# A change to a kernel

A Trainium2 kernel in Tile. Each change is traced through the code before it is run; then its result is given, and at the end why.

## The inputs

From the reference program:

~~~python
D_MODEL = 1024
BATCH = 1
SEQ = 1024
DEPTH = 2
N_MIXERS = 4
N_PER_MIXER = tuple((DEPTH - m + N_MIXERS - 1) // N_MIXERS for m in range(N_MIXERS))
PLE_DIM = 256
ROPE_THETA = 10000.0
EPS = 1e-6
Q_BLOCK = 128
D_FF = (-((-8 * D_MODEL) // 3) + 255) // 256 * 256
GLA_HEADS = 4
GLA_DK = D_MODEL // 2
GLA_DV = D_MODEL
GLA_HK = GLA_DK // GLA_HEADS
GLA_HV = GLA_DV // GLA_HEADS
GLA_RANK = 16
GLA_TAU = 16.0
GLA_CHUNK = 64
GLA_IN = 2 * GLA_DK + 2 * GLA_DV + 2 * GLA_RANK
DIFF_HEAD_DIM = 64
DIFF_HEADS = D_MODEL // (2 * DIFF_HEAD_DIM)
DIFF_IN = 3 * D_MODEL
SSD_D_INNER = 2 * D_MODEL
SSD_HEAD_DIM = 64
SSD_HEADS = SSD_D_INNER // SSD_HEAD_DIM
SSD_GROUPS = 8
SSD_STATE = 128
SSD_CONV = 5
SSD_CHUNK = 128
SSD_CONV_DIM = SSD_D_INNER + 2 * SSD_GROUPS * SSD_STATE
SSD_IN = SSD_D_INNER + SSD_CONV_DIM + 2 * SSD_HEADS
DIL_PAIRS = ((128, 1), (512, 4), (2048, 16))
DIL_GROUPS = len(DIL_PAIRS)
DIL_HEADS = 16
DIL_HEAD_DIM = 64
DIL_IN = 3 * DIL_GROUPS * DIL_WIDTH
~~~

The reference program's inputs, by name, type and shape:

~~~text
x: float32 [1, 1024, 1024]
p: float32 [2, 1, 1024, 256]
norm_mix: float32 [2, 1024]
norm_ffn: float32 [2, 1024]
ffn_w_in: float32 [2, 1024, 5632]
ffn_w_out: float32 [2, 2816, 1024]
ple_norm: float32 [2, 1024]
ple_w_gate: float32 [2, 1024, 1024]
ple_w_proj: float32 [2, 256, 1024]
gla_w_in: float32 [1, 1024, 3104]
gla_w_gate_f: float32 [1, 16, 512]
gla_b_gate_f: float32 [1, 512]
gla_w_gate_b: float32 [1, 16, 512]
gla_b_gate_b: float32 [1, 512]
gla_g_out: float32 [1, 256]
gla_w_out: float32 [1, 1024, 1024]
diff_w_in: float32 [1, 1024, 3072]
diff_g_q: float32 [1, 2, 64]
diff_g_k: float32 [1, 2, 64]
diff_lam_q1: float32 [1, 64]
diff_lam_k1: float32 [1, 64]
diff_lam_q2: float32 [1, 64]
diff_lam_k2: float32 [1, 64]
diff_g_sub: float32 [1, 128]
diff_w_out: float32 [1, 1024, 1024]
ssd_w_in: float32 [0, 1024, 6208]
ssd_conv_w: float32 [0, 5, 4096]
ssd_conv_b: float32 [0, 4096]
ssd_dt_bias_f: float32 [0, 32]
ssd_a_log_f: float32 [0, 32]
ssd_dt_bias_b: float32 [0, 32]
ssd_a_log_b: float32 [0, 32]
ssd_d: float32 [0, 32]
ssd_g_norm: float32 [0, 2048]
ssd_w_out: float32 [0, 2048, 1024]
dil_w_in: float32 [0, 1024, 9216]
dil_g_q: float32 [0, 3, 64]
dil_g_k: float32 [0, 3, 64]
dil_w_out: float32 [0, 1024, 1024]
~~~

## The kernel

This version passes the check below.

~~~python
import itertools
import math
from contextlib import ExitStack
import concourse.bass as bass
import concourse.tile as tile
from concourse import mybir
from concourse._compat import with_exitstack
F32 = mybir.dt.float32
F32R = mybir.dt.float32r
U32 = mybir.dt.uint32
AF = mybir.ActivationFunctionType
ALU = mybir.AluOpType
AX = mybir.AxisListType
PSUM = bass.MemoryType.PSUM
DRAM = bass.MemoryType.DRAM
P = 128
S = 1024
D = 1024
KT = D // P
NT = S // P
DFF = 2816
NJ = DFF // P
NG = NJ // 2
EPS = 1e-6
GH = 4
GDV = 256
CH = 64
NC = S // CH
TAU = 16.0
Q_SCALE = 128 ** -0.5
PACE = 3.1
DH = 8
LAMBDA_INIT = 0.8 - 0.6 * math.exp(-0.3)
ATT_SCALE = 64 ** -0.5
ALL = slice(None)
def f32(ap):
    return ap.bitcast(F32)
def sl(i, n=P):
    return slice(i * n, (i + 1) * n)
def both(pair, *idx):
    return pair[0][idx], pair[1][idx]
@with_exitstack
def kernel_body(
    ctx: ExitStack,
    tc: tile.TileContext,
    x, p, norm_mix, norm_ffn, ffn_w_in, ffn_w_out, ple_norm, ple_w_gate, ple_w_proj,
    gla_w_in, gla_w_gate_f, gla_b_gate_f, gla_w_gate_b, gla_b_gate_b, gla_g_out, gla_w_out,
    diff_w_in, diff_g_q, diff_g_k, diff_lam_q1, diff_lam_k1, diff_lam_q2, diff_lam_k2,
    diff_g_sub, diff_w_out,
    c_ident, c_mask, c_rope,
    out,
    dbg=None,
):
    nc = tc.nc
    x = x[0]
    out = out[0]
    const = ctx.enter_context(tc.tile_pool(name="const", bufs=1))
    praw = ctx.enter_context(tc.tile_pool(name="praw", bufs=4))
    pw = ctx.enter_context(tc.tile_pool(name="pw", bufs=6))
    ph = ctx.enter_context(tc.tile_pool(name="ph", bufs=8))
    tiny = ctx.enter_context(tc.tile_pool(name="tiny", bufs=4))
    psA = ctx.enter_context(tc.tile_pool(name="psA", bufs=2, space=PSUM))
    psB = ctx.enter_context(tc.tile_pool(name="psB", bufs=4, space=PSUM))
    dram = ctx.enter_context(tc.tile_pool(name="dram", bufs=1, space=DRAM))
    ident = const.tile([P, P], F32, name="ident")
    nc.sync.dma_start(ident, c_ident)
    identr = const.tile([P, P], F32R, name="identr")
    nc.vector.tensor_copy(identr, ident)
    mhalf = const.tile([P, 8], F32, name="mhalf")
    nc.vector.memset(mhalf, -0.5)
    def ptA(name):
        return psA.tile([P, 2, 512], F32, tag="A", name=name)
    def ptB(name):
        return psB.tile([P, 512], F32, tag="B", name=name)
    def ht(name, shape=None):
        return ph.tile([P] + (shape or [D]), F32, tag="h", name=name)
    def rawt(name, shape=None):
        return praw.tile([P] + (shape or [D]), F32, tag="raw", name=name)
    def open_pool(name, side="left"):
        return tc.alloc_tile_pool(name=name, bufs=1, side=side, reuse_waits="tile")
    def hi_lo(src, hi, lo, lo_eng=None):
        nc.scalar.copy(hi, src)
        (lo_eng or nc.vector).tensor_tensor(lo, src, f32(hi), ALU.subtract)
    def load_w(fill, shape, name, pool=None, tag="w", bufs=6, lo_eng=None):
        raw = rawt(name + "_raw", shape)
        for dst, src in fill(raw):
            nc.sync.dma_start(dst, src)
        hi = (pool or pw).tile([P] + shape, F32R, tag=tag, name=name + "_hi", bufs=bufs)
        lo = (pool or pw).tile([P] + shape, F32R, tag=tag, name=name + "_lo", bufs=bufs)
        hi_lo(raw, hi, lo, lo_eng or nc.gpsimd)
        return hi, lo
    def w_cols(w, k0, nk, c0, ncol):
        return w[k0 * P:(k0 + nk) * P, c0:c0 + ncol].rearrange("(k p) f -> p k f", p=P)
    def load_cols(w, k0, nk, c0, ncol, name):
        return load_w(lambda r: [(r, w_cols(w, k0, nk, c0, ncol))], [nk, ncol], name)
    def mm3(ps, lhs, rhs, start, stop):
        (lh, ll), (rh, rl) = lhs, rhs
        nc.tensor.matmul(ps, lh, rl, start=start, stop=False)
        nc.tensor.matmul(ps, ll, rh, start=False, stop=False)
        nc.tensor.matmul(ps, lh, rh, start=False, stop=stop)
    def rstd_of(ss, n, scale, name):
        r = tiny.tile([P, n], F32, tag=f"rstd{n}", name=name)
        nc.gpsimd.tensor_scalar(r, ss, scale, EPS, ALU.mult, ALU.add)
        nc.gpsimd.tensor_tensor(r, r, mhalf[:, :n], op=ALU.pow)
        return r
    def load_g(row, name):
        g = const.tile([P, D], F32, tag="grow", name=name)
        nc.sync.dma_start(g, row.partition_broadcast(P))
        return g
    def transpose_t(xn, hi, lo, name):
        for j in range(2):
            ps = ptB(f"{name}_tp{j}").rearrange("p (k t) -> p k t", t=P)
            for i in range(4):
                nc.tensor.transpose(ps[:, i, :], xn[:, sl(j * 4 + i)], ident)
            hi_lo(ps, hi[:, sl(j, 4), :], lo[:, sl(j, 4), :])
    def norm_t(h, g, hilo, name):
        xn = rawt(name + "_xn")
        ss = tiny.tile([P, 1], F32, tag="ss", name=name + "_ss")
        nc.scalar.activation(xn, h, AF.Square, accum_out=ss)
        r = rstd_of(ss, 1, 1.0 / D, name + "_r")
        nc.vector.scalar_tensor_tensor(xn, h, r, g, ALU.mult, ALU.mult)
        transpose_t(xn, hilo[0], hilo[1], name)
    def half_tiles(pool, half, name):
        return tuple(pool.tile([P, KT, 512], F32R, tag=f"x{half}{i}", name=f"{name}{half}{i}") for i in range(2))
    def hx_t(hx, t):
        return both(hx[t // 4], ALL, ALL, sl(t % 4))
    def hx_kt(hx, k, t):
        return both(hx[t // 4], ALL, k, sl(t % 4))
    def hx_k(hx, k, half):
        return both(hx[half], ALL, k)
    def dump(i, h):
        if dbg is not None:
            for t in range(NT):
                nc.sync.dma_start(dbg[i, sl(t), :], h[t])
    def gla(hx, hx_pool, norm_half):
        w_in, w_out = gla_w_in[0], gla_w_out[0]
        pool = open_pool("gla")
        mf = pool.tile([P, P], F32, name="mf")
        nc.sync.dma_start(mf, c_mask)
        reset = pool.tile([P, 512], F32, name="reset")
        nc.vector.memset(reset, 1.0)
        nc.vector.memset(reset.rearrange("p (c i) -> p c i", i=P)[:, :, 0:1], 0.0)
        scores = pool.tile([P, NT, P], F32, name="scores")
        ob = pool.tile([P, NT, GDV], F32, name="ob")
        wg = pool.tile([64, 512], F32, name="wg")
        nc.gpsimd.memset(wg, 0.0)
        nc.sync.dma_start(wg[0:16, :], gla_w_gate_f[0])
        nc.sync.dma_start(wg[32:48, :], gla_w_gate_b[0])
        bg = const.tile([P, 2, GH], F32, name="bg")
        nc.sync.dma_start(bg[:, 0, :], gla_b_gate_f[0].rearrange("(h p) -> p h", p=P))
        nc.sync.dma_start(bg[:, 1, :], gla_b_gate_b[0].rearrange("(h p) -> p h", p=P))
        gout = pool.tile([P, GDV], F32, name="gout")
        nc.sync.dma_start(gout, gla_g_out[0].partition_broadcast(P))
        rs = const.tile([P, GH, NT], F32, name="rs")
        o_dram = dram.tile([S, D], F32, name="o_dram")
        r_dram = dram.tile([S, D], F32, name="r_dram")
        zT = pool.tile([64, S], F32, name="zT")
        zraw = rawt("wz_raw", [KT, 64])
        nc.vector.memset(zraw, 0.0)
        for i in range(2):
            nc.sync.dma_start(zraw[:, :, 32 * i:32 * i + 16], w_cols(w_in, 0, KT, 3072 + 16 * i, 16))
        wz = tuple(pw.tile([P, KT, 64], F32R, tag="w", name=f"wz{i}") for i in range(2))
        hi_lo(zraw, wz[0], wz[1], nc.gpsimd)
        for half in range(2):
            norm_half(half)
            ps = ptB(f"z{half}")
            for k in range(KT):
                mm3(ps[:64, :], both(wz, ALL, k), hx_k(hx, k, half), k == 0, k == KT - 1)
            nc.scalar.copy(zT[:, sl(half, 512)], ps[:64, :])
        qT, kT, vt, gate = {}, {}, {}, {}
        class W:
            def __init__(self, c0, ncol, name):
                self.c0, self.ncol, self.name = c0, ncol, name
                self.nk = 1024 // ncol
                self.raw, self.pair = {}, {}
            def load(self):
                for i in range(KT // self.nk):
                    self.raw[i] = rawt(f"{self.name}_raw{i}", [self.nk, self.ncol])
                    nc.sync.dma_start(self.raw[i], w_cols(w_in, i * self.nk, self.nk, self.c0, self.ncol))
            def split(self, i):
                pair = tuple(pw.tile([P, self.nk, self.ncol], F32R, tag="w", name=f"{self.name}_{i}{j}") for j in range(2))
                raw = self.raw.pop(i)
                nc.scalar.copy(pair[0], raw)
                for c in (sl(0, self.nk // 2), sl(1, self.nk // 2)):
                    nc.gpsimd.tensor_tensor(pair[1][:, c], raw[:, c], f32(pair[0][:, c]), ALU.subtract)
                self.pair[i] = pair
            def parts(self):
                return range(KT // self.nk)
            def at(self, k):
                return both(self.pair[k // self.nk], ALL, k % self.nk)
        def trans_proj(w, dst, key, nm):
            t = ht(nm + "T", [2, 512])
            dst[key] = t.rearrange("p a b -> p (a b)")
            ps = ptA(nm + "ps")
            for half in range(2):
                for k in range(KT):
                    mm3(ps[:, half, :], w.at(k), hx_k(hx, k, half), k == 0, k == KT - 1)
                    yield 0.65
            nc.scalar.copy(t, ps)
        def tok_proj(w, emit, nm):
            for g in range(NT - 2, -1, -2):
                ps = ptA(nm + f"ps{g}").rearrange("p a (b f) -> p (a b) f", f=GDV)
                for i in (1, 0):
                    for k in range(KT):
                        mm3(ps[:, i, :], hx_kt(hx, k, g + i), w.at(k), k == 0, k == KT - 1)
                        if k % 2:
                            yield 0.65
                emit(g, ps[:, 0:2, :])
        def v_out(h):
            def emit(t, ps):
                v = pool.tile([P, 2, GDV], F32, tag="v", name=f"v{h}_{t}", bufs=7)
                nc.scalar.copy(v, ps)
                vt[h, t], vt[h, t + 1] = v[:, 0, :], v[:, 1, :]
            return emit
        def r_out(h):
            def emit(t, ps):
                r = pool.tile([P, 2, GDV], F32, tag="r", name=f"r{h}_{t}", bufs=2)
                nc.scalar.copy(r, ps)
                nc.sync.dma_start(r_dram[t * P:(t + 2) * P, sl(h, GDV)].rearrange("(b p) f -> p b f", p=P), r)
            return emit
        def jobs(names):
            offs = {"q": (0, P), "k": (512, P), "v": (1024, GDV), "r": (2048, GDV)}
            ws = [W(offs[n][0] + h * offs[n][1], offs[n][1], f"w{n}{h}") for n, h in names]
            ws[0].load()
            for i in ws[0].parts():
                ws[0].split(i)
            for j, (n, h) in enumerate(names):
                w = ws[j]
                nxt = ws[j + 1] if j + 1 < len(ws) else None
                if n in "qk":
                    gen = trans_proj(w, qT if n == "q" else kT, h, f"{n}{h}")
                else:
                    gen = tok_proj(w, (v_out if n == "v" else r_out)(h), f"{n}{h}")
                todo = []
                if nxt:
                    nxt.load()
                    todo = list(nxt.parts())
                    free = 6 - 2 * len(list(w.parts()))
                    early, todo = todo[:free // 2], todo[free // 2:]
                else:
                    early = []
                total = 32 if n in "vr" else 16
                for c, cost in enumerate(gen):
                    if early and c >= 2:
                        nxt.split(early.pop(0))
                    yield cost
                for i in early + todo:
                    nxt.split(i)
        def gates(h, d):
            B = ht(f"B{h}_{d}")
            bias = bg[:, d, h:h + 1]
            r32 = slice(32 * d, 32 * d + 32)
            tmps = []
            for half in range(2):
                ps = ptB(f"gps{h}{d}{half}")
                nc.tensor.matmul(ps, wg[r32, sl(h)], zT[r32, sl(half, 512)], start=True, stop=True)
                tmp = rawt(f"gt{h}{d}{half}", [2, 512])
                tmps.append(tmp)
                nc.scalar.activation(tmp[:, 0, :], ps, AF.Abs, bias=bias)
                nc.vector.tensor_scalar(tmp[:, 1, :], ps, bias, 0.0, ALU.add, ALU.min)
                nc.scalar.activation(tmp[:, 0, :], tmp[:, 0, :], AF.Exp, scale=-1.0)
                yield
            for tmp in tmps:
                nc.scalar.activation(tmp[:, 0, :], tmp[:, 0, :], AF.Ln, bias=1.0)
            yield
            for tmp in tmps:
                nc.gpsimd.tensor_tensor(tmp[:, 1, :], tmp[:, 1, :], tmp[:, 0, :], ALU.subtract)
            yield
            for half, tmp in enumerate(tmps):
                la = tmp[:, 1, :]
                Bh = B[:, sl(half, 512)]
                if d == 0:
                    nc.vector.tensor_tensor_scan(Bh, reset, la, 0.0, ALU.mult, ALU.add)
                else:
                    nc.vector.tensor_tensor_scan(Bh[:, ::-1], reset, la[:, ::-1], 0.0, ALU.mult, ALU.add)
            yield
            Bt = B.rearrange("p (t i) -> p t i", i=P)
            one = lambda i: Bt[:, :, i:i + 1].rearrange("p t i -> p (t i)")
            mid, end = one(CH - 1 + d), one(P - 1 if d == 0 else 0)
            m = pool.tile([P, 3, NT], F32, tag="mid", name=f"mid{h}_{d}", bufs=4)
            nc.gpsimd.tensor_scalar(m[:, 0, :], mid, 1.0 / TAU, None, ALU.mult)
            nc.gpsimd.tensor_scalar(m[:, 1, :], mid, -1.0 / TAU, None, ALU.mult)
            nc.gpsimd.tensor_tensor(m[:, 2, :], end, mid, ALU.subtract)
            a, nxt = (slice(0, NT - 1), slice(1, NT))[::1 - 2 * d]
            nc.gpsimd.tensor_tensor(m[:, 2, a], m[:, 2, a], mid[:, nxt], ALU.add)
            yield
            nc.scalar.activation(m[:, 2, :], m[:, 2, :], AF.Exp, scale=1.0 / TAU)
            gate[h, d] = (B, m)
        st = {}
        cur = {}
        def prep(h, d, t):
            B, m = gate[h, d]
            nm = f"{h}_{d}_{t}"
            ts = sl(t)
            ex = pool.tile([P, 2, P], F32, tag="ex", name="ex" + nm, bufs=2)
            nc.scalar.activation(ex[:, 0, :], B[:, ts], AF.Exp, scale=1.0 / TAU, bias=m[:, 1, t:t + 1])
            nc.scalar.activation(ex[:, 1, :], B[:, ts], AF.Exp, scale=-1.0 / TAU, bias=m[:, 0, t:t + 1])
            nc.vector.scalar_tensor_tensor(ex[:, 0, :], qT[h][:, ts], Q_SCALE, ex[:, 0, :], ALU.mult, ALU.mult)
            nc.vector.tensor_tensor(ex[:, 1, :], kT[h][:, ts], ex[:, 1, :], ALU.mult)
            qk = tuple(pool.tile([P, 2, P], F32R, tag=f"qk{i}", name=f"qk{i}{nm}", bufs=3) for i in range(2))
            hi_lo(ex, qk[0], qk[1])
            vv = tuple(pool.tile([P, GDV], F32R, tag=f"vv{i}", name=f"vv{i}{nm}", bufs=2) for i in range(2))
            st["x", h, d, t] = (ex, qk, vv)
        def score(h, d, t):
            ex, qk, vv = st["x", h, d, t]
            nm = f"{h}_{d}_{t}"
            ps = ptB("kups" + nm)
            nc.tensor.transpose(ps[:, :P], ex[:, 1, :], ident)
            ku = tuple(pool.tile([P, P], F32R, tag=f"ku{i}", name=f"ku{i}{nm}", bufs=2) for i in range(2))
            sp = ptB("sps" + nm)
            mm3(sp[:, :P], both(qk, ALL, 1), both(qk, ALL, 0), True, True)
            hi_lo(ps[:, :P], ku[0], ku[1])
            hi_lo(vt[h, t], vv[0], vv[1])
            st["k", h, d, t] = ku
            if d == 1:
                nc.scalar.copy(scores[:, t, :], sp[:, :P])
            else:
                nc.vector.copy_predicated(scores[:, t, :], mf.bitcast(U32), sp[:, :P])
                pT = tuple(pool.tile([P, P], F32R, tag=f"p{i}", name=f"p{i}{nm}", bufs=2) for i in range(2))
                hi_lo(scores[:, t, :], pT[0], pT[1])
                st["p", h, d, t] = pT
        def update(h, d, t, last):
            ex, qk, vv = st["x", h, d, t]
            ku = st.pop(("k", h, d, t))
            nm = f"{h}_{d}_{t}"
            st["s", h, d, t] = cur.get((h, d))
            if last:
                return
            alpha = gate[h, d][1][:, 2, t:t + 1]
            ups = ptB("ups" + nm)
            mm3(ups[:, :GDV], ku, vv, True, True)
            w = pool.tile([P, GDV], F32, tag="wst", name="wst" + nm, bufs=2)
            if (h, d) in cur:
                pw_, pal, _ = cur[h, d]
                nc.vector.scalar_tensor_tensor(w, pw_, pal, ups[:, :GDV], ALU.mult, ALU.add)
            else:
                nc.vector.tensor_copy(w, ups[:, :GDV])
            s2 = tuple(pool.tile([P, GDV], F32R, tag=f"s{i}", name=f"s{i}{nm}", bufs=2) for i in range(2))
            nc.scalar.activation(s2[0], w, AF.Copy, scale=alpha)
            nc.vector.scalar_tensor_tensor(s2[1], w, alpha, f32(s2[0]), ALU.mult, ALU.subtract)
            cur[h, d] = (w, alpha, s2)
        def output(h, d, t):
            ex, qk, vv = st.pop(("x", h, d, t))
            state = st.pop(("s", h, d, t))
            nm = f"{h}_{d}_{t}"
            if d == 1 and state is None:
                return
            ops = ptB("ops" + nm)[:, :GDV]
            if d == 0:
                mm3(ops, st.pop(("p", h, d, t)), vv, True, state is None)
            if state is not None:
                mm3(ops, both(qk, ALL, 0), state[2], d == 1, True)
            if d == 1:
                nc.scalar.copy(ob[:, t, :], ops)
                return
            o = pool.tile([P, GDV], F32, tag="o", name="o" + nm, bufs=2)
            if t == NT - 1:
                nc.vector.tensor_copy(o, ops)
            else:
                nc.vector.tensor_tensor(o, ob[:, t, :], ops, ALU.add)
            nc.scalar.activation(ops, o, AF.Square, accum_out=rs[:, h, t:t + 1])
            nc.gpsimd.tensor_tensor(o, o, gout, ALU.mult)
            nc.sync.dma_start(o_dram[sl(t), sl(h, GDV)], o)
        def run(gen):
            for _ in gen:
                pass
        run(gates(0, 1))
        run(gates(0, 0))
        run(jobs([("q", 0), ("k", 0), ("v", 0)]))
        steps = [(h, d, t) for h in range(GH) for d in (1, 0)
                 for t in (range(NT) if d == 0 else range(NT - 1, -1, -1))]
        filler = jobs([("q", 1), ("k", 1), ("v", 1), ("r", 0), ("q", 2), ("k", 2), ("v", 2),
                       ("q", 3), ("k", 3), ("v", 3), ("r", 1), ("r", 2)])
        due = 0.0
        def pump(amount):
            nonlocal due
            due += amount
            while due > 0:
                c = next(filler, None)
                if c is None:
                    return
                due -= c
        E = mybir.EngineType
        with tc.manual_schedule(engines={E.PE, E.DVE, E.Activation, E.Pool}):
            prep(*steps[0])
            gg = None
            for i in range(len(steps) + 1):
                now = steps[i] if i < len(steps) else None
                was = steps[i - 1] if i else None
                if i + 1 < len(steps):
                    prep(*steps[i + 1])
                if now:
                    if i % 16 == 1 and now[0] + 1 < GH:
                        gg = itertools.chain(gates(now[0] + 1, 1), gates(now[0] + 1, 0))
                    score(*now)
                pump(PACE * 0.4)
                if was:
                    update(*was, last=(i - 1) % 16 in (7, 15))
                if gg is not None and i % 16 >= 1:
                    next(gg, None)
                    if i % 16 == 14:
                        run(gg)
                pump(PACE * 0.3)
                if was:
                    h = was[0]
                    output(*was)
                    if i % 16 == 0:
                        nc.gpsimd.tensor_scalar(rs[:, h, :], rs[:, h, :], 1.0 / GDV, EPS, ALU.mult, ALU.add)
                        nc.gpsimd.tensor_tensor(rs[:, h, :], rs[:, h, :], mhalf, op=ALU.pow)
                pump(PACE * 0.3)
            run(filler)
        run(jobs([("r", 3)]))
        pool.release()
        hx_pool.release()
        pool = open_pool("glao")
        wo = [load_w(lambda r, k=k: [(r, w_out[sl(k), :])], [D], f"gwo{k}", pool, f"wo{k}", 2,
                     nc.vector if k % 2 else nc.gpsimd) for k in range(KT)]
        hs, gated = [], {}
        for t in range(NT):
            h = ht(f"h{t}")
            nc.sync.dma_start(h, x[sl(t), :])
            hs.append(h)
        def gate_t(t):
            o, r = rawt(f"go{t}o", [GH, GDV]), rawt(f"go{t}r", [GH, GDV])
            nc.sync.dma_start(o.rearrange("p a b -> p (a b)"), o_dram[sl(t), :])
            nc.sync.dma_start(r.rearrange("p a b -> p (a b)"), r_dram[sl(t), :])
            nc.scalar.activation(r, r, AF.Silu)
            for h in range(GH):
                nc.vector.scalar_tensor_tensor(o[:, h, :], o[:, h, :], rs[:, h, t:t + 1], r[:, h, :], ALU.mult, ALU.mult)
            return o.rearrange("p a b -> p (a b)")
        return hs, out_tiles(hs, wo, gate_t, "go"), pool
    def out_tiles(hs, wo, source, nm):
        src, pair = {}, {}
        for i in range(NT + 2):
            if i < NT:
                src[i] = source(i)
            if 1 <= i <= NT:
                pair[i - 1] = tuple(pw.tile([P, KT, P], F32R, tag="w", name=f"{nm}t{i}{j}") for j in range(2))
                transpose_t(src.pop(i - 1), pair[i - 1][0], pair[i - 1][1], f"{nm}t{i - 1}")
            if i >= 2:
                t = i - 2
                ps = ptA(f"{nm}{t}")
                for n in range(2):
                    for k in range(KT):
                        mm3(ps[:, n, :], both(pair[t], ALL, k), both(wo[k], ALL, sl(n, 512)), k == 0, k == KT - 1)
                h2 = hs[t].rearrange("p (a b) -> p a b", b=512)
                nc.vector.tensor_tensor(h2, h2, ps, ALU.add)
                yield t
    def ffn(layer, hs, hx, hx_pool):
        w_in, w_out = ffn_w_in[layer], ffn_w_out[layer]
        left = open_pool(f"ffn{layer}")
        acts, wos = {}, {}
        def in_proj(j):
            nm = f"f{layer}_{j}"
            ws = [load_cols(w_in, 0, KT, c + j * P, P, f"{nm}w{i}") for i, c in enumerate((0, DFF))]
            pair = tuple(left.tile([P, S], F32R, tag="act", name=f"{nm}a{i}", bufs=6) for i in range(2))
            wos[j] = load_w(lambda r: [(r, w_out[sl(j), :])], [D], nm + "o", left, "wo", 4)
            sil = left.tile([P, 2, 512], F32, tag="sil", name=nm + "sil", bufs=2)
            pss = []
            for w in ws:
                ps = ptA(nm + "ps")
                for half in range(2):
                    for k in range(KT):
                        mm3(ps[:, half, :], both(w, ALL, k), hx_k(hx, k, half), k == 0, k == KT - 1)
                pss.append(ps)
            for half in range(2):
                nc.scalar.activation(sil[:, half, :], pss[0][:, half, :], AF.Silu)
                nc.vector.tensor_tensor(sil[:, half, :], sil[:, half, :], pss[1][:, half, :], ALU.mult)
                hi_lo(sil[:, half, :], pair[0][:, sl(half, 512)], pair[1][:, sl(half, 512)])
            acts[j] = pair
        def out_tile(g, t):
            for n in range(2):
                ps = ptB(f"f{layer}o{g}_{t}_{n}")
                cs = sl(n, 512)
                for i, j in enumerate((2 * g, 2 * g + 1)):
                    mm3(ps, both(acts[j], ALL, sl(t)), both(wos[j], ALL, cs), i == 0, i == 1)
                nc.vector.tensor_tensor(hs[t][:, cs], hs[t][:, cs], ps, ALU.add)
        for j in range(NJ):
            in_proj(j)
            if j >= 2 and j % 2 == 0:
                for t in range(NT):
                    out_tile(j // 2 - 1, t)
        hx_pool.release()
        def tiles():
            for t in range(NT):
                out_tile(NG - 1, t)
                yield t
        return tiles(), left
    def ple_weights(layer):
        right = open_pool(f"plew{layer}", "right")
        wgt = [load_w(lambda r, k=k: [(r, ple_w_gate[layer][sl(k), :])], [D], f"pg{layer}{k}", right, f"pg{k}", 2)
               for k in range(KT)]
        wpr = [load_w(lambda r, k=k: [(r, ple_w_proj[layer][sl(k), :])], [D], f"pp{layer}{k}") for k in range(2)]
        return right, wgt, wpr
    def ple_norm_t(layer, h, g, t, scr):
        nm = f"pn{layer}{t}"
        pair = tuple(scr.tile([P, KT, P], F32R, tag=f"pn{i}", name=f"{nm}{i}", bufs=2) for i in range(2))
        norm_t(h, g, pair, nm)
        pt = scr.tile([P, 256], F32, tag="pt", name=nm + "pt", bufs=2)
        nc.sync.dma_start(pt, p[layer, 0][sl(t), :])
        ps = ptB(nm + "pps")
        for i in range(2):
            nc.tensor.transpose(ps[:, sl(i)], pt[:, sl(i)], ident)
        pp = tuple(scr.tile([P, 256], F32R, tag=f"pp{i}", name=f"{nm}pp{i}", bufs=2) for i in range(2))
        hi_lo(ps[:, 0:256], pp[0], pp[1])
        return pair, pp
    def ple_t(layer, h, t, normed, wgt, wpr, scr):
        nm = f"pl{layer}{t}"
        pair, pp = normed
        sig = scr.tile([P, 2, 512], F32, tag="sig", name=nm + "sig")
        ps = ptA(nm + "g")
        for n in range(2):
            for k in range(KT):
                mm3(ps[:, n, :], both(pair, ALL, k), both(wgt[k], ALL, sl(n, 512)), k == 0, k == KT - 1)
            nc.scalar.activation(sig[:, n, :], ps[:, n, :], AF.Sigmoid)
        for n in range(2):
            pps = ptB(f"{nm}p{n}")
            for k in range(2):
                mm3(pps, both(pp, ALL, sl(k)), both(wpr[k], ALL, sl(n, 512)), k == 0, k == 1)
            nc.vector.tensor_tensor(sig[:, n, :], sig[:, n, :], pps, ALU.mult)
            nc.vector.tensor_tensor(h[:, sl(n, 512)], h[:, sl(n, 512)], sig[:, n, :], ALU.add)
    def diff(hx, close_hx, h_dram):
        w_in, w_out = diff_w_in[0], diff_w_out[0]
        pool = open_pool("diff")
        o_dram = dram.tile([S, D], F32, name="od_dram")
        gd = const.tile([P, D], F32, tag="grow", name="gd")
        gqk, gsub = gd[:, 0:256], gd[:, 256:384]
        nc.sync.dma_start(gqk[:, 0:128], diff_g_q[0].rearrange("a b -> (a b)").partition_broadcast(P))
        nc.sync.dma_start(gqk[:, 128:256], diff_g_k[0].rearrange("a b -> (a b)").partition_broadcast(P))
        nc.vector.tensor_scalar(gqk[:, 0:128], gqk[:, 0:128], ATT_SCALE, None, ALU.mult)
        nc.sync.dma_start(gsub, diff_g_sub[0].partition_broadcast(P))
        nc.vector.tensor_scalar(gsub, gsub, 1.0 - LAMBDA_INIT, None, ALU.mult)
        lam = rawt("lam", [6, 64])
        for i, a in enumerate((diff_lam_q1, diff_lam_q2, diff_lam_k1, diff_lam_k2)):
            nc.sync.dma_start(lam[:, i, :], a[0].partition_broadcast(P))
        nc.vector.tensor_tensor(lam[:, 4:6, :], lam[:, 0:2, :], lam[:, 2:4, :], ALU.mult)
        ls = const.tile([P, 2], F32, name="ls")
        nc.vector.tensor_reduce(ls, lam[:, 4:6, :], AX.X, ALU.add)
        nc.scalar.activation(ls, ls, AF.Exp)
        neglam = const.tile([P, 1], F32, name="neglam")
        nc.vector.tensor_tensor(neglam, ls[:, 1:2], ls[:, 0:1], ALU.subtract)
        nc.vector.tensor_scalar(neglam, neglam, -LAMBDA_INIT, None, ALU.add)
        N = DH * NT
        wq, wv, kst, qs, vs, st = {}, {}, {}, {}, {}, {}
        raws = {}
        v_dram = dram.tile([S, D], F32, name="v_dram")
        g4 = lambda z: z.rearrange("p (g d) -> p g d", d=64)
        sw = lambda z: z.rearrange("p (g s d) -> p g s d", s=2, d=32)
        def v_load(b, i):
            if b < 4:
                raws["v", b, i] = r = rawt(f"dwv{b}{i}_raw", [4, 256])
                nc.sync.dma_start(r, w_cols(w_in, 4 * i, 4, 2 * D + b * 256, 256))
        def v_split(b, i):
            if b >= 4:
                return
            raw = raws.pop(("v", b, i))
            wv[b, i] = tuple(ht(f"dwv{b}{i}{j}", [4, 256]) for j in range(2))
            hi, lo = (w.bitcast(F32R) for w in wv[b, i])
            nc.scalar.copy(hi, raw)
            nc.gpsimd.tensor_tensor(lo, raw, f32(hi), ALU.subtract)
        def values():
            for b in range(4):
                for half in range(2):
                    ps = ptA(f"dv{b}{half}").rearrange("p a (b f) -> p (a b) f", f=256)
                    for i in range(4):
                        for k in range(KT):
                            w = tuple(w.bitcast(F32R)[:, k % 4] for w in wv[b, k // 4])
                            mm3(ps[:, i, :], hx_kt(hx, k, 4 * half + i), w, k == 0, k == KT - 1)
                        if half == 0 and i == 0:
                            v_load(b + 1, 0)
                        if i == 2:
                            v_split(b + 1, half)
                            if half == 0:
                                v_load(b + 1, 1)
                        if i < 3:
                            yield
                    v = pw.tile([P, 4, 256], F32, tag="w", name=f"dvo{b}{half}")
                    nc.scalar.copy(v, ps)
                    nc.sync.dma_start(v_dram[half * 512:(half + 1) * 512, sl(b, 256)]
                                      .rearrange("(k p) f -> p k f", p=P), v)
                    yield
        def load_v(h):
            if h < DH:
                raws["h", h] = r = rawt(f"dv{h}_raw", [NT, P])
                nc.sync.dma_start(r, v_dram[:, sl(h)].rearrange("(k p) f -> p k f", p=P))
        def split_v(h):
            if h < DH:
                raw = raws.pop(("h", h))
                vs[h] = tuple(pw.tile([P, NT, P], F32R, tag="w", name=f"dv{h}{j}") for j in range(2))
                hi_lo(raw, vs[h][0], vs[h][1], nc.gpsimd)
        def load_raw(hh, i):
            if hh < DH:
                raws[hh, i] = r = rawt(f"dqk{hh}{i}_raw", [4, 256])
                nc.sync.dma_start(r[:, :, 0:P], w_cols(w_in, 4 * i, 4, hh * P, P))
                nc.sync.dma_start(r[:, :, P:256], w_cols(w_in, 4 * i, 4, D + hh * P, P))
        def split_hi(hh, i):
            if hh < DH:
                src, tag = (ph, "h") if hh % 2 else (pw, "w")
                pair = tuple(src.tile([P, 4, 256], F32R, tag=tag, name=f"dw{hh}{i}{j}") for j in range(2))
                wq[hh, i] = pair
                nc.scalar.copy(pair[0], raws[hh, i])
        def split_lo(hh, i, eng, part=None):
            if hh < DH:
                pair, raw = wq[hh, i], raws[hh, i]
                c = ALL if part is None else sl(part, 2)
                eng.tensor_tensor(pair[1][:, c], raw[:, c], f32(pair[0][:, c]), ALU.subtract)
        def att_s(i):
            h, t = divmod(i, NT)
            pss = []
            for c in range(2):
                ps = ptA(f"da{h}_{t}s{c}")
                for n in range(2):
                    for s in range(2):
                        nc.tensor.matmul(ps[:, n, :], qs[i][:, c, :], kst[h][:, 2 * c + s, sl(n, 512)],
                                         start=s == 0, stop=s == 1)
                pss.append(ps)
            mx = tiny.tile([P, 2], F32, tag="mx", name=f"da{i}mx")
            l = tiny.tile([P, 2], F32, tag="l", name=f"da{i}l")
            st["s", i] = (pss, mx, l, [])
        def att_max(i):
            pss, mx, l, es = st["s", i]
            for c in range(2):
                nc.vector.tensor_reduce(mx[:, c:c + 1], pss[c], AX.XY, ALU.max, negate=True)
        def att_exp(i, c):
            pss, mx, l, es = st["s", i]
            e = ph.tile([P, 2, 512], F32, tag="h", name=f"da{i}e{c}")
            nc.scalar.activation(e, pss[c], AF.Exp, bias=mx[:, c:c + 1], accum_out=l[:, c:c + 1])
            es.append(e)
        def att_coef(i):
            pss, mx, l, es = st["s", i]
            r = tiny.tile([P, 2], F32, tag="rl", name=f"da{i}r", bufs=6)
            nc.vector.reciprocal(r, l)
            cf = tiny.tile([P, 1], F32, tag="cf", name=f"da{i}cf")
            nc.vector.scalar_tensor_tensor(cf, l[:, 0:1], neglam, r[:, 1:2], ALU.mult, ALU.mult)
            st["c", i] = (r, cf)
        def att_d(i):
            es = st.pop(("s", i))[3]
            r, cf = st.pop(("c", i))
            nc.vector.scalar_tensor_tensor(es[0], es[1], cf, es[0], ALU.mult, ALU.add)
            st["d", i] = es[0].rearrange("p a b -> p (a b)")
            st["l", i] = r
        def att_t(i):
            e = st.pop(("d", i))
            pss = []
            for j in range(2):
                ps = ptB(f"da{i // NT}_{i % NT}_tp{j}").rearrange("p (k t) -> p k t", t=P)
                for k in range(4):
                    nc.tensor.transpose(ps[:, k, :], e[:, sl(j * 4 + k)], ident)
                pss.append(ps)
            if i % 2 == 0:
                st["dt"] = tuple(pool.tile([P, KT, 2, P], F32R, tag=f"dt{j}", name=f"da{i}dt{j}") for j in range(2))
            st["t", i] = (pss, st["dt"])
        def att_hi(i, j):
            pss, dt = st["t", i]
            nc.scalar.copy(dt[0][:, sl(j, 4), i % 2, :], pss[j])
        def att_lo(i, j):
            pss, dt = st["t", i]
            nc.vector.tensor_tensor(dt[1][:, sl(j, 4), i % 2, :], pss[j], f32(dt[0][:, sl(j, 4), i % 2, :]), ALU.subtract)
        def att_v(i):
            h = i // NT
            st.pop(("t", i - 1))
            dt = st.pop(("t", i))[1]
            av = ptB(f"da{h}_{i % NT}av")
            for k in range(KT):
                mm3(av[:, 0:256], both(vs[h], ALL, k), tuple(z[:, k].rearrange("p a t -> p (a t)") for z in dt),
                    k == 0, k == KT - 1)
            st["v", i] = av
        def att_oc(i):
            oT = pool.tile([P, 256], F32, tag="oT", name=f"da{i}oT")
            nc.scalar.copy(oT, st.pop(("v", i))[:, 0:256])
            st["oT", i] = oT
        def att_ot(i):
            oT = st.pop(("oT", i))
            ps = ptB(f"da{i // NT}_{i % NT}_ob").rearrange("p (a t) -> p a t", t=P)
            for j in range(2):
                nc.tensor.transpose(ps[:, j, :], oT[:, sl(j)], ident)
            ss = tiny.tile([P, 2], F32, tag="ss2", name=f"da{i}ss")
            for j in range(2):
                nc.scalar.activation(ps[:, 2 + j, :], ps[:, j, :], AF.Square, scale=st["l", i - 1 + j][:, 0:1],
                                     accum_out=ss[:, j:j + 1])
            rr = rstd_of(ss, 2, 1.0 / P, f"da{i}rr")
            for j in range(2):
                nc.gpsimd.tensor_tensor(rr[:, j:j + 1], rr[:, j:j + 1], st.pop(("l", i - 1 + j))[:, 0:1], ALU.mult)
            st["o", i] = (ps, rr)
        def att_out(i):
            h, t = divmod(i, NT)
            ps, rr = st.pop(("o", i))
            o = pool.tile([P, 2, P], F32, tag="o", name=f"da{i}o", bufs=1)
            for j in range(2):
                nc.vector.scalar_tensor_tensor(o[:, j, :], ps[:, j, :], rr[:, j:j + 1], gsub, ALU.mult, ALU.mult)
            nc.sync.dma_start(o_dram[(t - 1) * P:(t + 1) * P, sl(h)].rearrange("(j p) f -> p j f", p=P), o)
        def pr_mm(u):
            h, t = divmod(u, NT)
            ps = ptB(f"dp{h}_{t}")
            for k in range(KT):
                mm3(ps[:, 0:256], hx_kt(hx, k, t), both(wq[h, k // 4], ALL, k % 4), k == 0, k == KT - 1)
            tmp = rawt(f"dp{u}tmp", [4, 256])
            rope = pool.tile([P, 2, 64], F32, tag="rope", name=f"rope{u}", bufs=2)
            nc.sync.dma_start(rope, c_rope[t])
            st["p", u] = (ps, tmp, rope)
        def pr_sq(u):
            ps, tmp, rope = st["p", u]
            nc.scalar.activation(tmp[:, 0, :], ps[:, 0:256], AF.Square)
        def pr_r(u):
            ps, tmp, rope = st["p", u]
            ss = tiny.tile([P, 4], F32, tag="ss4", name=f"dp{u}ss")
            nc.vector.tensor_reduce(ss, g4(tmp[:, 0, :]), AX.X, ALU.add)
            st["r", u] = rstd_of(ss, 4, 1.0 / 64, f"dp{u}r")
        def pr_n(u):
            ps, tmp, rope = st["p", u]
            r = st.pop(("r", u))
            nc.vector.tensor_tensor(g4(tmp[:, 1, :]), g4(ps[:, 0:256]), r.unsqueeze(2).broadcast_to([P, 4, 64]), ALU.mult)
        def pr_rope(u):
            ps, tmp, rope = st["p", u]
            qk, a, b = tmp[:, 1, :], tmp[:, 2, :], tmp[:, 3, :]
            nc.gpsimd.tensor_tensor(qk, qk, gqk, ALU.mult)
            nc.gpsimd.tensor_tensor(g4(a), g4(qk), rope[:, 0:1, :].broadcast_to([P, 4, 64]), ALU.mult)
            for s in range(2):
                nc.gpsimd.tensor_tensor(sw(b)[:, :, s, :], sw(qk)[:, :, 1 - s, :],
                                        rope[:, 1:2, sl(s, 32)].broadcast_to([P, 4, 32]), ALU.mult)
            nc.gpsimd.tensor_tensor(a, a, b, ALU.add)
        def pr_hl(u):
            a = st.pop(("p", u))[1][:, 2, :]
            hl = pool.tile([P, 640], F32R, tag="hl", name=f"hl{u}", bufs=2)
            qq = hl[:, 0:256].rearrange("p (c d) -> p c d", d=128)
            kk = hl[:, 256:640].rearrange("p (c d) -> p c d", d=192)
            nc.scalar.copy(qq[:, :, 0:64], g4(a)[:, 0:2, :])
            nc.scalar.copy(kk[:, :, 0:64], g4(a)[:, 2:4, :])
            nc.gpsimd.tensor_tensor(qq[:, :, 64:128], g4(a)[:, 0:2, :], f32(qq[:, :, 0:64]), ALU.subtract)
            nc.gpsimd.tensor_tensor(kk[:, :, 64:128], g4(a)[:, 2:4, :], f32(kk[:, :, 0:64]), ALU.subtract)
            nc.scalar.copy(kk[:, :, 128:192], g4(a)[:, 2:4, :])
            st["hl", u] = (qq, kk)
        def pr_t(u):
            h, t = divmod(u, NT)
            qq, kk = st.pop(("hl", u))
            if t == 0:
                kst[h] = pool.tile([P, 4, S], F32R, tag="kst", name=f"kst{h}", bufs=2)
            tp = ptB(f"dp{h}_{t}tk").bitcast(F32R).rearrange("p (c t) -> p c t", t=P)
            for c in range(2):
                for s in range(2):
                    nc.tensor.transpose(tp[:, 2 * c + s, :], kk[:, c, s * 64:s * 64 + P], identr)
            nc.scalar.copy(kst[h][:, :, sl(t)], f32(tp))
            tp = ptB(f"dp{h}_{t}tq").bitcast(F32R).rearrange("p (c t) -> p c t", t=P)
            for c in range(2):
                nc.tensor.transpose(tp[:, c, :], qq[:, c, :], identr)
            qs[u] = pool.tile([P, 2, P], F32R, tag="q", name=f"dq{u}", bufs=9)
            nc.scalar.copy(qs[u], f32(tp[:, 0:2, :]))
        def step(i):
            cur, pa = (0 <= j < N for j in (i, i - 1))
            av = pa and i % 2 == 0
            ov = 0 <= i - 2 < N and i % 2 == 1
            u, pu, pt = i + 10, i + 9, i + 8
            has_u, has_pu, has_pt = (0 <= j < N for j in (u, pu, pt))
            hh, ut = divmod(u, NT)
            if has_u and ut == 2:
                load_raw(hh + 1, 0)
            if has_u and ut == 4:
                load_raw(hh + 1, 1)
            if i >= -1 and i % NT == NT - 1:
                load_v((i + 1) // NT)
            if cur:
                att_s(i)
            if ov:
                att_oc(i - 2)
            if cur:
                att_max(i)
            if pa:
                att_t(i - 1)
                att_hi(i - 1, 0)
            if cur:
                att_exp(i, 0)
            if has_pu:
                pr_hl(pu)
            if pa:
                att_lo(i - 1, 0)
                att_hi(i - 1, 1)
            if cur:
                att_exp(i, 1)
            if pa:
                att_lo(i - 1, 1)
            if has_u:
                pr_mm(u)
            if ov:
                att_ot(i - 2)
            if cur:
                att_coef(i)
            if has_u:
                pr_sq(u)
                pr_r(u)
            if cur:
                att_d(i)
            if has_u:
                pr_n(u)
                pr_rope(u)
            if has_pt:
                pr_t(pt)
            if ov:
                att_out(i - 2)
            if av:
                att_v(i - 1)
            if i >= 0 and i % NT == 0:
                split_v(i // NT)
            if has_u and ut == 5:
                split_hi(hh + 1, 0)
                split_lo(hh + 1, 0, nc.gpsimd, 0)
            if has_u and ut == 6:
                split_lo(hh + 1, 0, nc.gpsimd, 1)
                split_hi(hh + 1, 1)
                split_lo(hh + 1, 1, nc.vector, 0)
            if has_u and ut == 7:
                split_lo(hh + 1, 1, nc.vector, 1)
        for j in range(2):
            v_load(0, j)
            v_split(0, j)
        for j in range(2):
            load_raw(0, j)
        E = mybir.EngineType
        with tc.manual_schedule(engines={E.PE, E.DVE, E.Activation, E.Pool}):
            gen = values()
            for j in range(2):
                next(gen)
                split_hi(0, j)
                split_lo(0, j, nc.vector)
            for i in range(-10, 0):
                step(i)
                for j in range(3):
                    next(gen, None)
            for _ in gen:
                pass
            for i in range(0, N + 2):
                step(i)
        close_hx[1]()
        pool.release()
        close_hx[0]()
        pool = open_pool("diffo")
        wo = [load_w(lambda r, k=k: [(r, w_out[sl(k), :])], [D], f"dwo{k}", pool, f"wo{k}", 2,
                     nc.vector if k % 2 else nc.gpsimd) for k in range(KT)]
        hs = []
        for t in range(NT):
            h = ht(f"h2_{t}")
            nc.sync.dma_start(h, h_dram[sl(t), :])
            hs.append(h)
        def load_o(t):
            o = rawt(f"do{t}")
            nc.sync.dma_start(o, o_dram[sl(t), :])
            return o
        return hs, out_tiles(hs, wo, load_o, "do"), pool
    hx_pool = open_pool("hxg", "right")
    hx = [half_tiles(hx_pool, i, "hxg") for i in range(2)]
    g = load_g(norm_mix[0], "gm0")
    xs = []
    for t in range(NT):
        xt = ht(f"x{t}")
        nc.sync.dma_start(xt, x[sl(t), :])
        xs.append(xt)
    def norm_half(half):
        for t in range(4 * half, 4 * half + 4):
            norm_t(xs[t], g, hx_t(hx, t), f"nx{t}")
    hs, tiles, left = gla(hx, hx_pool, norm_half)
    h_dram = dram.tile([S, D], F32, name="h_dram")
    for layer in range(2):
        hx_pool = open_pool(f"hxf{layer}", "right")
        hx = [half_tiles(hx_pool, i, f"hxf{layer}") for i in range(2)]
        g = load_g(norm_ffn[layer], f"gf{layer}")
        for t in tiles:
            norm_t(hs[t], g, hx_t(hx, t), f"nf{layer}{t}")
        dump(3 * layer, hs)
        left.release()
        tiles, left = ffn(layer, hs, hx, hx_pool)
        g = load_g(ple_norm[layer], f"gp{layer}")
        wright, wgt, wpr = ple_weights(layer)
        for t in tiles:
            pass
        dump(3 * layer + 1, hs)
        left.release()
        if layer == 0:
            hx0_pool = open_pool("hxd0")
            hx0 = half_tiles(hx0_pool, 0, "hxd")
        scr = open_pool(f"ple{layer}")
        if layer == 0:
            g2 = scr.tile([P, D], F32, name="g2")
            nc.sync.dma_start(g2, norm_mix[1].partition_broadcast(P))
        normed = {}
        for t in range(NT + 1):
            if t < NT:
                normed[t] = ple_norm_t(layer, hs[t], g, t, scr)
            if t >= 1:
                u = t - 1
                ple_t(layer, hs[u], u, normed[u], wgt, wpr, scr)
                dst = h_dram if layer == 0 else out
                nc.sync.dma_start(dst[sl(u), :], hs[u])
                if layer == 0 and u < 4:
                    norm_t(hs[u], g2, both(hx0, ALL, ALL, sl(u)), f"nd{u}")
        dump(3 * layer + 2, hs)
        wright.release()
        if layer == 1:
            scr.release()
        else:
            hx1_pool = open_pool("hxd1", "right")
            hx1 = half_tiles(hx1_pool, 1, "hxd")
            for u in range(4, NT):
                norm_t(hs[u], g2, both(hx1, ALL, ALL, sl(u - 4)), f"nd{u}")
            scr.release()
            hs, tiles, left = diff([hx0, hx1], (hx0_pool.release, hx1_pool.release), h_dram)
_INS = ['x', 'p', 'norm_mix', 'norm_ffn', 'ffn_w_in', 'ffn_w_out', 'ple_norm', 'ple_w_gate', 'ple_w_proj',
        'gla_w_in', 'gla_w_gate_f', 'gla_b_gate_f', 'gla_w_gate_b', 'gla_b_gate_b', 'gla_g_out', 'gla_w_out',
        'diff_w_in', 'diff_g_q', 'diff_g_k', 'diff_lam_q1', 'diff_lam_k1', 'diff_lam_q2', 'diff_lam_k2',
        'diff_g_sub', 'diff_w_out']
_OUTS = [((1, 1024, 1024), 'float32')]
def _constants():
    import numpy as np
    i = np.arange(P)
    fwd = i[:, None] <= i[None, :]
    inv = np.float32(10000.0) ** (-np.arange(32, dtype=np.float32) * np.float32(2.0) / np.float32(64))
    ang = np.arange(S, dtype=np.float32)[:, None] * inv[None, :]
    cos, sin = np.cos(ang), np.sin(ang)
    rope = np.stack([np.concatenate([cos, cos], 1), np.concatenate([-sin, sin], 1)], 1)
    rope = rope.reshape(NT, P, 2, 64)
    return {
        'c_ident': np.eye(P, dtype=np.float32),
        'c_mask': fwd.astype(np.float32),
        'c_rope': np.ascontiguousarray(rope, dtype=np.float32),
    }
def kernel(**inputs):
    import numpy as _np
    import concourse.bacc as _bacc
    import concourse.tile as _tile
    from concourse import mybir as _mybir
    from concourse.bass_utils import run_bass_kernel_spmd as _run
    nc = _bacc.Bacc("TRN2", target_bir_lowering=False, num_devices=1)
    arrays, args = {}, []
    given = {name: _np.ascontiguousarray(inputs[name]) for name in _INS}
    given.update(_constants())
    for name, a in given.items():
        arrays[f"in_{name}_dram"] = a
        args.append(nc.dram_tensor(f"in_{name}_dram", a.shape, _mybir.dt.from_np(a.dtype), kind="ExternalInput").ap())
    for i, (shape, dtype) in enumerate(_OUTS):
        dt = _mybir.dt.from_np(_np.dtype(dtype))
        args.append(nc.dram_tensor(f"out_{i}_dram", shape, dt, kind="ExternalOutput").ap())
    with _tile.TileContext(nc) as tc:
        kernel_body(tc, *args)
    r = _run(nc, [arrays], core_ids=[0])
    return r.results[0]["out_0_dram"]
~~~

## The check

Each version is built for the chip and then run in the instruction-level simulator with its race detector on. The run must end, and the outputs must be finite and agree with the reference within bounds. A version can fail by a data race, a semaphore race, a deadlock, NaN or inf, wrong values, a read of memory that it has not written, or a refusal by the build. The simulator fills memory that was never written with NaN and refuses most reads of bytes that still belong to an earlier tile. Tile gives a tile its slot at its first write; tiles of one tag take their slots in the order in which the code first writes them, while other ready work may be reordered; a deadlock over slots is found when the kernel is built. The race detector takes semaphore waits and drains, with what follows from them, as order. Queue order serves between TensorE's matmuls and transposes, except in the row-tile case below; on another engine it does not order a compute instruction's write after an earlier compute instruction's read, whatever the distance. It also counts as data races, when nothing orders them, two engines on one PSUM bank and 32-partition quadrant, reads included; two matmuls from different row tiles of one tiling mode into one bank and quadrant; and two Pool instructions in which different Q7 cores both read or both write the same 16 partitions, the cores being counted from each operand's start partition. A wait on an engine's compute instruction covers its earlier compute instructions. Most reads of SBUF or PSUM bytes last written under another tensor's name are refused, padding included.

## Change 1, to the kernel above

~~~diff
--- before.py
+++ after.py
@@ -617,10 +617,9 @@
             mx = tiny.tile([P, 2], F32, tag="mx", name=f"da{i}mx")
             l = tiny.tile([P, 2], F32, tag="l", name=f"da{i}l")
             st["s", i] = (pss, mx, l, [])
-        def att_max(i):
+        def att_max(i, c):
             pss, mx, l, es = st["s", i]
-            for c in range(2):
-                nc.vector.tensor_reduce(mx[:, c:c + 1], pss[c], AX.XY, ALU.max, negate=True)
+            nc.vector.tensor_reduce(mx[:, c:c + 1], pss[c], AX.XY, ALU.max, negate=True)
         def att_exp(i, c):
             pss, mx, l, es = st["s", i]
             e = ph.tile([P, 2, 512], F32, tag="h", name=f"da{i}e{c}")
@@ -694,24 +693,25 @@
             ps = ptB(f"dp{h}_{t}")
             for k in range(KT):
                 mm3(ps[:, 0:256], hx_kt(hx, k, t), both(wq[h, k // 4], ALL, k % 4), k == 0, k == KT - 1)
-            tmp = rawt(f"dp{u}tmp", [4, 256])
             rope = pool.tile([P, 2, 64], F32, tag="rope", name=f"rope{u}", bufs=2)
             nc.sync.dma_start(rope, c_rope[t])
-            st["p", u] = (ps, tmp, rope)
+            st["ps", u] = (ps, rope)
         def pr_sq(u):
-            ps, tmp, rope = st["p", u]
+            ps, rope = st.pop(("ps", u))
+            tmp = (ht if u % 2 else rawt)(f"dp{u}tmp", [4, 256])
+            nc.scalar.copy(tmp[:, 1, :], ps[:, 0:256])
             nc.scalar.activation(tmp[:, 0, :], ps[:, 0:256], AF.Square)
+            st["p", u] = (tmp, rope)
         def pr_r(u):
-            ps, tmp, rope = st["p", u]
             ss = tiny.tile([P, 4], F32, tag="ss4", name=f"dp{u}ss")
-            nc.vector.tensor_reduce(ss, g4(tmp[:, 0, :]), AX.X, ALU.add)
+            nc.vector.tensor_reduce(ss, g4(st["p", u][0][:, 0, :]), AX.X, ALU.add)
             st["r", u] = rstd_of(ss, 4, 1.0 / 64, f"dp{u}r")
         def pr_n(u):
-            ps, tmp, rope = st["p", u]
+            tmp = st["p", u][0]
             r = st.pop(("r", u))
-            nc.vector.tensor_tensor(g4(tmp[:, 1, :]), g4(ps[:, 0:256]), r.unsqueeze(2).broadcast_to([P, 4, 64]), ALU.mult)
+            nc.vector.tensor_tensor(g4(tmp[:, 1, :]), g4(tmp[:, 1, :]), r.unsqueeze(2).broadcast_to([P, 4, 64]), ALU.mult)
         def pr_rope(u):
-            ps, tmp, rope = st["p", u]
+            tmp, rope = st["p", u]
             qk, a, b = tmp[:, 1, :], tmp[:, 2, :], tmp[:, 3, :]
             nc.gpsimd.tensor_tensor(qk, qk, gqk, ALU.mult)
             nc.gpsimd.tensor_tensor(g4(a), g4(qk), rope[:, 0:1, :].broadcast_to([P, 4, 64]), ALU.mult)
@@ -720,7 +720,7 @@
                                         rope[:, 1:2, sl(s, 32)].broadcast_to([P, 4, 32]), ALU.mult)
             nc.gpsimd.tensor_tensor(a, a, b, ALU.add)
         def pr_hl(u):
-            a = st.pop(("p", u))[1][:, 2, :]
+            a = st.pop(("p", u))[0][:, 2, :]
             hl = pool.tile([P, 640], F32R, tag="hl", name=f"hl{u}", bufs=2)
             qq = hl[:, 0:256].rearrange("p (c d) -> p c d", d=128)
             kk = hl[:, 256:640].rearrange("p (c d) -> p c d", d=192)
@@ -749,6 +749,7 @@
             cur, pa = (0 <= j < N for j in (i, i - 1))
             av = pa and i % 2 == 0
             ov = 0 <= i - 2 < N and i % 2 == 1
+            out_ = 0 <= i - 3 < N and i % 2 == 0
             u, pu, pt = i + 10, i + 9, i + 8
             has_u, has_pu, has_pt = (0 <= j < N for j in (u, pu, pt))
             hh, ut = divmod(u, NT)
@@ -758,44 +759,46 @@
                 load_raw(hh + 1, 1)
             if i >= -1 and i % NT == NT - 1:
                 load_v((i + 1) // NT)
-            if cur:
-                att_s(i)
             if ov:
                 att_oc(i - 2)
             if cur:
-                att_max(i)
+                att_s(i)
             if pa:
                 att_t(i - 1)
+            if cur:
+                att_max(i, 0)
+            if has_pu:
+                pr_n(pu)
+                pr_rope(pu)
+            if cur:
+                att_max(i, 1)
+            if pa:
                 att_hi(i - 1, 0)
             if cur:
                 att_exp(i, 0)
-            if has_pu:
-                pr_hl(pu)
             if pa:
-                att_lo(i - 1, 0)
                 att_hi(i - 1, 1)
             if cur:
                 att_exp(i, 1)
             if pa:
+                att_lo(i - 1, 0)
                 att_lo(i - 1, 1)
+            if out_:
+                att_out(i - 3)
             if has_u:
                 pr_mm(u)
+            if cur:
+                att_coef(i)
+                att_d(i)
+            if has_pu:
+                pr_hl(pu)
             if ov:
                 att_ot(i - 2)
-            if cur:
-                att_coef(i)
             if has_u:
                 pr_sq(u)
                 pr_r(u)
-            if cur:
-                att_d(i)
-            if has_u:
-                pr_n(u)
-                pr_rope(u)
             if has_pt:
                 pr_t(pt)
-            if ov:
-                att_out(i - 2)
             if av:
                 att_v(i - 1)
             if i >= 0 and i % NT == 0:
@@ -827,7 +830,7 @@
                     next(gen, None)
             for _ in gen:
                 pass
-            for i in range(0, N + 2):
+            for i in range(0, N + 3):
                 step(i)
         close_hx[1]()
         pool.release()
~~~

### Trace

1. Hunks in diff order.
   - `att_max(i, c)`: one reduction per call, writing one column of `mx` from one "A" PSUM tile.
   - `pr_mm`: drops `tmp`; stores `("ps", u)`.
   - `pr_sq`: makes `tmp` from `ht` for odd `u`, `rawt` for even; ScalarE copies `ps` into `tmp[:, 1, :]`, then squares. Touches tags "h" (8 slots), "raw" (4) and "B".
   - `pr_r`, `pr_n`, `pr_rope`, `pr_hl`: new tuple layout; `pr_n` works in place on SBUF.
   - `step`: `out_` at `i - 3`; `att_oc` goes ahead of `att_s`; `pr_n`/`pr_rope` move to the step after `pr_sq`; `pr_hl` goes later; `att_coef`/`att_d` go earlier.
   - Main loop runs to `N + 3`.

2. `att_max`. Both columns of `mx` are written by calls (i,0) and (i,1) before `att_exp(i, 0)` and `att_exp(i, 1)` are issued. The tile dependency supplies the waits; nothing else reads `mx`. Closed.

3. New operands. `nc.scalar.copy(tmp[:, 1, :], ps[:, 0:256])` reads PSUM and writes SBUF, which the Trainium skill permits for ScalarE. `pr_n` writes its own input with identical patterns; the operation is elementwise and `r` is a separate tile. `pr_rope` reads `tmp[:, 1, :]` and writes slices 2 and 3 before `pr_hl` reads slice 2. Every byte read was written under the same tile. Closed.

4. Dictionary keys. `("ps", u)` is set in `pr_mm` and popped in `pr_sq` in the same step. `("p", u)` and `("r", u)` are set at step u-10 and used at step u-9, where `pu = i + 9 = u`. `pr_n`, `pr_rope` and `pr_hl` come in that order. `pr_t(u)` at step u-8 finds `("hl", u)`. Closed.

5. The output delay. `att_ot(i - 2)` runs at odd i and sets `("o", i - 2)`. At i+1, even, `att_out((i + 1) - 3)` is the same index. The first is i=4, `att_out(1)`; the last is i=66, `att_out(63)`, within `range(0, 67)`. The "B" tile `ob` now lives into the next step: there it is held with the two transposes from `att_t`, three of four slots. `att_lo` and `att_out` release these before `pr_sq` reads the new `dp` tile. Closed.

6. Tag "h" in the main loop. Residents are at most four `wq` tiles of an odd head, two `e` tiles and one odd `tmp`, which is seven. `es[0]` of step i-1 is released by `att_t(i - 1)` on TensorE before `att_exp(i, 0)`. Eight slots suffice in the steady state. Closed there, but the prologue also keeps `wv` in this tag.

7. Question: does the prologue still fit? `values()` yields four times per (b, half), so chunk n has b = n//8, half = (n//4)%2, i = n%4. Chunks 0 and 1 precede the loop. Step `-10 + m` is followed by chunks 2+3m, 3+3m, 4+3m. `v_split(b+1, half)` occurs at each i == 2: chunks 2, 6, 10, 14, 18, 22. `wv[b]` has its last matmul at chunk 8b+7.

8. First trips. Before the loop `wv[0]` holds 4 slots; chunk 2 adds `wv[1, 0]`, giving 6. Step -9 makes `tmp1` in "h": 7. Chunk 6 wants two more: the hi takes slot 8 and the lo waits. TensorE can finish chunk 7 without that lo, and there is no `step` between chunks 6 and 7, so `wv[0]` releases four slots. This one resolves.

   At step -7, `wv[1]` (4), `wv[2, 0]` (2) and `tmp3` make 7. Step -6 runs `pr_hl(3)` and frees `tmp3` before chunk 14 takes two: 8. No wait.

9. Middle trip. Chunk 15 ends `wv[1]`, so before step -5 only `wv[2]` is live: 4. In step -5, u = 5:
   - `pr_sq(5)` makes `tmp5` with `ht`, since 5 % 2 is 1: 5 live.
   - `ut == 5` calls `split_hi(1, 0)`; `hh % 2` is 1, so `(ph, "h")` gives two tiles, written there and by `split_lo`: 7 live.

   Chunks 17, 18, 19 follow. Chunk 18 is b=2, half=0, i=2, so `v_split(3, 0)` asks for two: hi on ScalarE is the eighth, and `nc.gpsimd.tensor_tensor(lo, raw, f32(hi), ALU.subtract)` first writes a ninth.

10. Question: which of the eight can be released while Pool stands at that write? The block is `manual_schedule` with PE, DVE, Activation and Pool, so each follows code order.
    - `tmp5`: its remaining readers include `pr_rope(5)` and the Pool subtractions of `pr_hl(5)`, both in step -4, behind the blocked Pool write.
    - `wq[1, 0]`: two tiles, first read by `pr_mm(8)` at step -2, and needed until `pr_mm(15)`.
    - `wv[3, 0]` hi: read from chunk 24 onward.
    - `wv[2]`: four tiles, all read up to chunk 23.

11. Can TensorE reach chunk 23? Its order is chunks 18, 19, step -4, chunks 20 to 22, step -3, chunk 23. Step -3 has `pt = i + 8 = 5`, so `pr_t(5)` transposes `kk` and `qq` of `hl(5)`. Those bytes include `qq[:, :, 64:128]` and `kk[:, :, 64:128]`, written by Pool in `pr_hl(5)` at step -4, after the blocked write. Moreover its input slice 2 comes from `pr_rope(5)`, also Pool and also after it. So TensorE cannot pass `pr_t(5)`.

    The cycle is: Pool's lo write waits for a slot; the earliest slot needs chunk 23 on TensorE or Pool's own later reads; chunk 23 is behind `pr_t(5)`; `pr_t(5)` needs Pool's later work.

12. Cross-check against the earlier version. There `tmp5` was in "raw", so chunk 18 gave exactly 4+2+2 = 8 and Pool went on. `split_hi(1, 1)` at the end of step -4 then waited on ScalarE for `wv[2]`, but `pr_hl(5)` was already behind it in ScalarE's order, so TensorE could get through `pr_t(5)` to chunk 23. The count agrees with a version that builds, with no slot spare; the added odd `tmp` is the ninth tile.

13. Weighing. Layout, keys, the delayed output and the steady-state slots close. The "h" tag in the prologue does not: at chunk 18 nine tiles are needed at once, and every release is behind the blocked Pool instruction. The fixed orders of Pool and TensorE make it independent of timing, and slot cycles are found at the build. The forecast is a deadlock.

Verdict before the run: it deadlocks (chance of passing: 4 in 100).

### Result

The version deadlocked.

~~~text
DeadlockException: Deadlock detected!
Tile gf1_20281 (needed by I-20282, InstDMACopy from kernel.py::108) is waiting for a slot of tag 'grow' of pool 'const' (bufs=1); all of that tag's slots are held by gd_11664.
Tile rope7_12739 (needed by I-12740, InstDMACopy from kernel.py::697) is waiting for a slot of tag 'rope' of pool 'diff' (bufs=2); all of that tag's slots are held by rope5_12456, rope6_12599.
Tile dwv301_12536 (needed by I-12538, InstTensorTensor from kernel.py::560) is waiting for a slot of tag 'h' of pool 'ph' (bufs=8); all of that tag's slots are held by dp5tmp_12464, dw100_12483, dw101_12484, dwv200_12142, dwv201_12143, dwv210_12367, dwv211_12368, dwv300_12535.
If the tiles on a line above must be live at the same time, raise bufs= for their tag or give some of them another tag.
  line 943, in kernel: with _tile.TileContext(nc) as tc:
~~~

## Trying a fix

Steps 9 to 11 found this: dwv301_12536 is the blocked ninth "h" tile, and dp5tmp_12464 is the extra holder. The rope7 and gf1 lines follow from it. The repair must keep odd prologue temporaries, tmp7 and tmp9 included, out of "h" while wv lives.

~~~diff
--- before.py
+++ after.py
@@ -699,5 +699,5 @@
         def pr_sq(u):
             ps, rope = st.pop(("ps", u))
-            tmp = (ht if u % 2 else rawt)(f"dp{u}tmp", [4, 256])
+            tmp = (ht if u > 9 and u % 2 else rawt)(f"dp{u}tmp", [4, 256])
             nc.scalar.copy(tmp[:, 1, :], ps[:, 0:256])
             nc.scalar.activation(tmp[:, 0, :], ps[:, 0:256], AF.Square)
~~~

Chunk 18 then needs exactly 4+2+2 = 8 "h" slots, so Pool proceeds and TensorE can reach chunk 23. From u = 11, wq, e and tmp need at most seven. The risk moves to "raw": steps -6 to -4 fill its four slots, but pr_hl(u-1) precedes pr_sq(u), so only one temporary is live at a time. "B" stays within four. A pass is likely; a hidden race remains possible. Chance of passing: 87 in 100.

The patched version passed the check.

The pass confirms that the prologue fits once its odd temporaries stay in "raw"; the patched version was not run on a chip. The patch cures the fault and gives up the alternation for u = 1 to 9. "must keep odd prologue temporaries" is too wide: step 8 lets tmp3 fit and finds that tmp1 costs only a wait that resolves, and tmp9 would wait only for chunk 31, which TensorE can reach. A test for u = 5 and 7 would likely do.

## Why change 1 failed

The rule comes from the check's terms and the code: a tile takes its slot at its first write, and in a `manual_schedule` block a blocked write on a listed engine holds back everything later in the block on that engine. A tag may be asked for more tiles than `bufs` only where one of them can be released without the blocked write and without anything held back behind it, as at chunk 6 in step 8, where TensorE can still finish chunk 7. In the earlier kernel `rawt` kept each temporary out of "h", which left the tag exactly full at that chunk.

On a chip. The build stops while the instructions are being ordered, so no program exists and nothing reaches a chip.

The trace in hindsight. Steps 9 to 11 decided it, and step 12's count of eight without the temporary is what the patched version restores there.

Step 10 is false in a detail: it says of `wq[1, 0]` "first read by `pr_mm(8)` at step -2", but `split_lo(1, 0, nc.gpsimd, 0)` already reads `f32(pair[0][:, c])` in step -5. Its "read from chunk 24 onward" for the `wv[3, 0]` hi likewise leaves out the blocked subtraction in chunk 18, which reads `f32(hi)`. The release at `pr_mm(15)` stands, so the cycle does too.

Step 6's bound of seven in the main loop could not be tested by the failing build. The patched version keeps the alternation from u = 11 and passes, which agrees with it, as it does with the closings of steps 2 to 5.

To carry over. When a change moves a temporary to another pool tag or lengthens its life, recount that tag's live tiles at every first write in the prologue as well as the main loop. If the count exceeds `bufs`, check whether every release sits behind the blocked write, in its own engine's fixed order or through what another engine waits for.
